# A change to a kernel

A Trainium2 kernel in raw Bass. Each change is traced through the code before it is run; then its result is given, and at the end why.

## The inputs

From the reference program:

~~~python
D_MODEL = 1024
BATCH = 1
SEQ = 256
DEPTH = 1
PLE_DIM = 256
HEAD_DIM = 64
NSA_HEADS = 8
NSA_KV_GROUPS = 2
NSA_GROUP_SIZE = NSA_HEADS // NSA_KV_GROUPS
NSA_CMP_LEN = 32
NSA_CMP_STRIDE = 16
NSA_SLC_BLOCK = 64
NSA_SLC_TOPK = 16
NSA_LOCAL_BLOCKS = 2
NSA_WINDOW = 512
DSA_HEADS = 8
IDX_HEADS = 8
IDX_DIM = 32
DSA_TOPK_MAX = 256
Q_BLOCK = 128
REL_BUCKETS = 32
REL_MAX_EXACT = 16
REL_MAX_DIST = 128
N_EXPERTS = 32
TOP_K = 4
D_FF = 1024
SWIGLU_LIMIT = 7.0
SWIGLU_ALPHA = 1.702
MOE_ROWS = 256
EPS = 1e-6
NEG_INF = -1e30
NSA_W = NSA_HEADS * HEAD_DIM
DSA_W = DSA_HEADS * HEAD_DIM
IN_SPLITS = (NSA_W, 6 * NSA_KV_GROUPS * HEAD_DIM, 3 * NSA_HEADS, DSA_W, DSA_W, DSA_W,
             IDX_HEADS * IDX_DIM, IDX_DIM, IDX_HEADS, D_MODEL, D_MODEL)
D_IN = sum(IN_SPLITS)
kernel_name = "hybrid_nsa_dsa_moe_block"
_drawn_inputs = setup_inputs
def setup_inputs(seed: int = 0) -> dict:
    key = jax.random.key(seed)
    ks = jax.random.split(key, 32)
    f32 = jnp.float32
    def nrm(k, shape, fan_in):
        return jax.random.normal(k, shape, f32) * (fan_in ** -0.5)
    def gain(k, shape):
        return 1.0 + 0.1 * jax.random.normal(k, shape, f32)
    L, dh = DEPTH, HEAD_DIM
    return {
        "x": jax.random.normal(ks[0], (BATCH, SEQ, D_MODEL), f32),
        "p": jax.random.normal(ks[1], (DEPTH, BATCH, SEQ, PLE_DIM), f32),
        "w_in": nrm(ks[2], (L, D_MODEL, D_IN), D_MODEL),
        "g_mix": gain(ks[3], (L, D_MODEL)),
        "g_q_nsa": gain(ks[4], (L, dh)),
        "g_k_nsa": gain(ks[5], (L, dh)),
        "g_q_dsa": gain(ks[6], (L, dh)),
        "g_k_dsa": gain(ks[7], (L, dh)),
        "pe_ck": 0.5 * jax.random.normal(ks[8], (L, NSA_CMP_LEN, dh), f32),
        "w_ck1": nrm(ks[9], (L, NSA_CMP_LEN, dh, dh), NSA_CMP_LEN * dh),
        "w_ck2": nrm(ks[10], (L, dh, dh), dh),
        "pe_cv": 0.5 * jax.random.normal(ks[11], (L, NSA_CMP_LEN, dh), f32),
        "w_cv1": nrm(ks[12], (L, NSA_CMP_LEN, dh, dh), NSA_CMP_LEN * dh),
        "w_cv2": nrm(ks[13], (L, dh, dh), dh),
        "w_branch_a": nrm(ks[14], (L, NSA_W, D_MODEL), NSA_W),
        "w_branch_b": nrm(ks[15], (L, DSA_W, D_MODEL), DSA_W),
        "w_out": nrm(ks[16], (L, D_MODEL, D_MODEL), D_MODEL),
        "rel_bias": 0.5 * jax.random.normal(ks[17], (REL_BUCKETS, NSA_HEADS + DSA_HEADS), f32),
        "g_ffn": gain(ks[18], (L, D_MODEL)),
        "w_router": nrm(ks[19], (L, D_MODEL, N_EXPERTS), D_MODEL),
        "b_router": 0.01 * jax.random.normal(ks[20], (L, N_EXPERTS), f32),
        "w_e1": nrm(ks[21], (L, N_EXPERTS, D_MODEL, 2 * D_FF), D_MODEL),
        "b_e1": 0.01 * jax.random.normal(ks[22], (L, N_EXPERTS, 2 * D_FF), f32),
        "w_e2": nrm(ks[23], (L, N_EXPERTS, D_FF, D_MODEL), D_FF),
        "b_e2": 0.01 * jax.random.normal(ks[24], (L, N_EXPERTS, D_MODEL), f32),
        "g_ple": gain(ks[25], (L, D_MODEL)),
        "w_ple": nrm(ks[26], (L, PLE_DIM, D_MODEL), PLE_DIM),
        "w_ple_gate": nrm(ks[27], (L, D_MODEL, D_MODEL), D_MODEL),
    }
def setup_inputs(seed=0):
    import zlib
    import numpy as np
    out = dict(_drawn_inputs(seed))
    spreads = {}
    factors = {'b_router': 2.967, 'b_e1': 8.0, 'b_e2': 8.0, 'g_ple': 3.34}
    for name, (base, spread) in spreads.items():
        noise = np.random.default_rng([zlib.crc32(name.encode()), seed]).standard_normal(out[name].shape)
        drawn = base * np.exp(spread * noise) if base else spread * noise
        out[name] = __import__('jax').numpy.asarray(drawn.astype(out[name].dtype))
    for name, factor in factors.items():
        out[name] = (out[name] * factor).astype(out[name].dtype)
    return out
~~~

## The kernel

This version passes the check below. Parts that the changes do not touch are left out, as marked.

~~~python
import math
from contextlib import ExitStack
import numpy as np
import concourse.bass as bass
from concourse import mybir
F32 = mybir.dt.float32
BF16 = mybir.dt.bfloat16
I32 = mybir.dt.int32
ALU = mybir.AluOpType
ACT = mybir.ActivationFunctionType
AX = mybir.AxisListType
P = 128
SEQ, DM = 256, 1024
TT = SEQ // P
KT = DM // P
DH, HEADS, GROUPS, HPG = 64, 8, 2, 4
CMP_LEN, CMP_STRIDE = 32, 16
NCMP = (SEQ - CMP_LEN) // CMP_STRIDE + 1
# ... lines 19 to 22 left out
NE, TOPK, DFF = 32, 4, 1024
LIMIT, ALPHA = 7.0, 1.702
EPS = 1e-6
NEG = -1e30
BLOCKED, TAKEN = -3e38, -3.4e38
PLE = 256
# ... lines 29 to 38 stand in the diff
O_NQ, O_KV, O_NG, O_DQ, O_DK, O_DV, O_IQ, O_IK, O_IW, O_GA = 0, 512, 1280, 1304, 1816, 2328, 2840, 3096, 3128, 3136
ZW = O_GA
CHUNKS = [(O_IQ, O_GA - O_IQ), (O_DQ, 512), (O_DK, 512), (O_NQ, 512), (O_KV, 512), (O_KV + 512, O_DQ - O_KV - 512),
          (O_DV, 512), (O_GA, 512), (O_GA + 512, 512), (O_GA + 1024, 512), (O_GA + 1536, 512)]
# ... lines 43 to 77 left out
def block_kernel(nc, io, out):
    ctx = ExitStack()
    with ctx:
        def sb(name, words):
            return ctx.enter_context(nc.sbuf_tensor(name, [P, words], F32))
        def sem(name):
            return ctx.enter_context(nc.semaphore(name))
        ring = sb("ring", PIECES * 4096)
        wbuf = sb("wbuf", 4 * 4096)
        xres = sb("xres", TT * DM)
        hT = sb("hT", KT * SEQ)
        gat = sb("gat", TT * 2 * DM)
        oT = sb("oT", 2 * 4 * SEQ)
        misc = sb("misc", 2000)
        ps = [ctx.enter_context(nc.psum_tensor(f"ps{b}", [P, 512], F32)) for b in range(8)]
        class Take:
            def __init__(self, t, at=0):
                self.t, self.at = t, at
            def __call__(self, *shape, parts=P, dt=F32):
                n = int(np.prod(shape))
                words = n if dt != BF16 else (n + 1) // 2
                ap = self.t[0:parts, self.at:self.at + words]
                self.at += words
                if dt != F32:
                    ap = ap.bitcast(dt)
                if len(shape) == 2:
                    ap = ap.rearrange("p (a b) -> p a b", a=shape[0])
                if len(shape) == 3:
                    ap = ap.rearrange("p (a b c) -> p a b c", a=shape[0], b=shape[1])
                assert self.at <= self.t.shape[1], (self.at, self.t.shape)
                return ap
# ... lines 109 to 115 left out
        ident, tri, ones, iota1 = m(128), m(128), m(128), m(2, 64)
# ... lines 117 to 119 left out
        wr, br = m(KT, NE), m(NE)
        rs, ssx = m(2), m(2)
        half = m(64)
        lgx, ex = m(TT, NE), m(TT, NE)
        Mb = m(TT, NE, dt=BF16)
        tri_ones = m(2, P, dt=BF16)
        top8, lg = m(TT, 8), m(TT, NE)
        sm2, cmax = m(TT, 2), m(1)
        cmaxi = m(1, dt=I32)
# ... lines 129 to 165 left out
        gffn = g0(RUN * P, parts=KT // RUN)
        tab, onehot, erow = g0(16, parts=BUCKETS + 1), g0(384, parts=BUCKETS + 1), g0(384, parts=16)
        ot0 = Take(oT)
# ... lines 169 to 172 left out
        wck1 = wbuf[:, 3 * 4096:3 * 4096 + 2048].rearrange("p (a l e) -> p a l e", a=2, l=16)
        L = ring[:, 22528:24576].rearrange("p (b h s) -> p b h s", b=4, h=2)
        hTv = hT[:, :].rearrange("p (k t) -> p k t", k=KT)
        x = xres[:, :].rearrange("p (t d) -> p t d", t=TT)
        gates = gat[:, :].rearrange("p (t n) -> p t n", t=TT)
        oTv = oT[:, :].rearrange("p (m j t) -> p m j t", m=2, j=4)
        wa = wbuf[:, 0:4096].rearrange("p (j n) -> p j n", j=4)
# ... lines 180 to 204 stand in the diff
        er_rep = nc.dram_tensor("rel_rows_repeated", [16, P, ERW], F32).ap()
        ld_const, ld_consts, ld_x, ld_xb, ld_small, ld_tab, ld_ck = (sem(n) for n in ("ld_const", "ld_consts", "ld_x", "ld_xb", "ld_small", "ld_tab", "ld_ck"))
        ld_w = [sem(f"ld_w{i}") for i in range(4)]
        ld_wab, ld_wo, ld_bias, st_er, st_rep, ld_route, ld_b1, ld_be2, ld_p, ld_ple, ld_ple_gate = (
            sem(n) for n in ("ld_wab", "ld_wo", "ld_bias", "st_er", "st_rep", "ld_route", "ld_b1", "ld_be2", "ld_p", "ld_ple", "ld_ple_gate"))
        piece = [sem(f"piece{i}") for i in range(NS)]
        gates_ready, zeroed, x_sq, x_rs, t_ps, t_ev, z_ps, z_ev = (
            sem(n) for n in ("gates_ready", "zeroed", "x_sq", "x_rs", "t_ps", "t_ev", "z_ps", "z_ev"))
        ikrep_ready, i_ps, i_rl, i_used, score_cut, selm_ready = (
            sem(n) for n in ("ikrep_ready", "i_ps", "i_rl", "i_used", "score_cut", "selm_ready"))
        n_var, n_rs, qn_ready = sem("n_var"), sem("n_rs"), sem("qn_ready")
        er_ps, er_sb = sem("er_ps"), sem("er_sb")
        zb_ready, h_ps, h_exp, hid_ready, kc_ps, kc_copied, v4_ready, kcn_ready = (
            sem(n) for n in ("zb_ready", "h_ps", "h_exp", "hid_ready", "kc_ps", "kc_copied", "v4_ready", "kcn_ready"))
        c_log, c_exp, c_ready = sem("c_log"), sem("c_exp"), sem("c_ready")
        s_ps, s_log, s_exp, s_prob, bd_ready, o_ps, o_ev = (
# ... lines 221 to 229 stand in the diff
                self.eng, self.s, self.n = eng, s, 0
            def __call__(self, ins):
                self.n += 1
                ins.then_inc(self.s, 1)
# ... lines 234 to 237 left out
        def expert_sems(tag):
            names = ("pieces_used", "s_ready", "sel_ready", "xe_ps", "xe_ready", "gc_ready", "lin_ready", "glu_ready", "sig_ready",
                     "act_ready", "at_ps", "at_ready", "wst_ps", "ws_ready", "wst_ready", "out_ready")
            return {n: sem(f"{n}_{tag}") for n in names}
        y_done, pl_ps, pl_ev, pt_ps, pt_ev = (sem(n) for n in ("y_done", "pl_ps", "pl_ev", "pt_ps", "pt_ev"))
        w1 = io["w_e1"][0].rearrange("e (q p r) n -> e q p r n", p=P, r=RUN)
        w2 = io["w_e2"][0].rearrange("e (h p r) n -> e h p r n", p=P, r=RUN2)
        first = dict(s=expert_sems("a"), piece=piece, col=0, visits=NE, pre=1)
        rest = dict(s=expert_sems("b"), piece=[sem(f"piece_b{i}") for i in range(NS)], col=NE, visits=(ROUNDS - 1) * NE, pre=0)
        def position(n):
            return n if n < PLE_AT else n + 1
# ... lines 249 to 255 stand in the diff
            else:
                eng.dma_start(slots[at].rearrange("p (r n) -> p r n", r=RUN2), w2[e, i - UP]).then_inc(signal, 16)
        def load_first(eng, n):
            eng_slot = position(n) % NS
            load(eng, n // PIECES, n % PIECES, eng_slot, piece[eng_slot])
        def rows_of(k):
            at = (k // RUN) * RUN * P + k % RUN
            return slice(at, at + RUN * P - RUN + 1, RUN)
        def expert_pe(te, a):
            s, col = a["s"], a["col"]
            mm, tr = nc.tensor.matmul, nc.tensor.transpose
            G, Lb, O, T = ps[0], ps[1], ps[2], ps[3]
            def gather(start=False):
                for k in range(KT):
                    if start and k % 4 == 0:
                        te.wait_ge(hp_ready, 3 + k // 4)
                    for t in range(TT):
                        for q in range(3):
# ... lines 274 to 284 stand in the diff
            if a is first:
                te.wait_ge(wt_ready, 1)
# ... lines 287 to 293 stand in the diff
                te.wait_ge(s["xe_ready"], it + 1)
                for i in range(UP):
                    at, landed = where(i)
                    te.wait_ge(a["piece"][at], landed)
                    for r in range(RUN):
                        k = RUN * i + r
                        for n in range(4):
                            l = mm((G, Lb)[n // 2][(n % 2) * SLOTS:(n % 2 + 1) * SLOTS, :], xeT[:, k, :],
                                   slots[at][:, r * 2 * DFF + n * 512:r * 2 * DFF + (n + 1) * 512], start=False, stop=k == KT - 1)
# ... lines 303 to 311 stand in the diff
                l.then_inc(s["wst_ps"], 1)
                te.wait_ge(s["s_ready"], it + 2)
                gather()
                te.wait_ge(s["wst_ready"], it + 2)
                te.wait_ge(s["act_ready"], it + 1)
                for j in range(4):
                    l = tr(T[:, j * P:(j + 1) * P], act[:, j:512:RUN2], ident)
                l.then_inc(s["at_ps"], 1)
                te.wait_ge(s["at_ready"], it + 1)
                te.wait_ge(s["xe_ready"], it + 2)
                for i in range(UP, PIECES):
                    at, landed = where(i)
                    te.wait_ge(a["piece"][at], landed)
                    for r in range(RUN2):
                        h = i - UP
                        for n in range(2):
                            l = mm(O[n * SLOTS:(n + 1) * SLOTS, :], actT[:, r, h * SLOTS:(h + 1) * SLOTS],
                                   slots[at][:, r * DM + n * 512:r * DM + (n + 1) * 512], start=h == 0 and r == 0, stop=h == 1 and r == RUN2 - 1)
# ... lines 330 to 346 stand in the diff
            n_max = largest(te) if a is first else None
            te.wait_ge(s["out_ready"], a["visits"] + 1)
            te.wait_ge(s["wst_ready"], a["visits"] + 1)
            scatter().then_inc(y_done, 1)
            return n_max
        def ple_pe(te):
            mm, tr = nc.tensor.matmul, nc.tensor.transpose
            te.wait_ge(ld_p, 16)
            for k in range(2):
                for t in range(TT):
                    l = tr(ps[3][:, k * SEQ + t * P:k * SEQ + (t + 1) * P], pin[:, t, k * P:(k + 1) * P], ident)
# ... lines 358 to 368 left out
        def ple_act(sc):
            sc.wait_ge(pt_ps, 1)
            nc.scalar.copy(pT, ps[3][:, :].rearrange("p (k t) -> p k t", k=2)).then_inc(pt_ev, 1)
            for i in range(4):
                sc.wait_ge(pl_ps, i + 1)
                nc.scalar.copy(pl[:, i // 2, (i % 2) * 512:(i % 2 + 1) * 512], ps[(0, 1, 3, 0)[i]][:, :]).then_inc(pl_ev, 1)
        def expert_act(sc, a):
            s = a["s"]
            if a is first:
                sc.wait_ge(s["wst_ps"], 1)
                nc.scalar.copy(wST, ps[3][:, 0:TT * P]).then_inc(s["wst_ready"], 1)
            def visit(it):
                sc.wait_ge(s["gc_ready"], it + 1)
                nc.scalar.activation(sg, gc, ACT.Sigmoid, scale=ALPHA).then_inc(s["sig_ready"], 1)
                sc.wait_ge(s["wst_ps"], it + (1 + a["pre"]))
                nc.scalar.copy(wST, ps[3][:, 0:TT * P]).then_inc(s["wst_ready"], 1)
                sc.wait_ge(s["at_ps"], it + 1)
                nc.scalar.copy(actT.rearrange("p j t -> p (j t)"), ps[3][:, :]).then_inc(s["at_ready"], 1)
                sc.wait_ge(s["pieces_used"], it * PIECES + PIECES)
                nc.scalar.copy(oe, ps[2][:, :]).then_inc(s["out_ready"], 1)
# ... lines 389 to 397 left out
        def expert_dve(ve, a):
# ... lines 399 to 404 left out
            def pick(e):
                d.tensor_copy(sel, idmod[0:96, e].to_broadcast([96, SLOTS])).then_inc(s["sel_ready"], 1)
            def take_rows():
                d.tensor_tensor(xeT, ps[2][:, :].rearrange("p (k c) -> p k c", k=KT), bc(gT[:, 16:24], SLOTS), ALU.mult).then_inc(s["xe_ready"], 1)
            if a is rest:
                d.memset(oe, 0.0).then_inc(s["out_ready"], 1)
                d.memset(wST, 0.0).then_inc(s["wst_ready"], 1)
                one_hot(slice(col, col + 1))
            if a is rest:
                ve.wait_ge(first["s"]["sel_ready"], NE + 1)
            pick(slice(0, 1))
            if a is first:
                ve.wait_ge(b1_cast, 2)
            ve.wait_ge(s["xe_ps"], 1)
            take_rows()
            with ve.Fori(0, a["visits"]) as it:
                one_hot(bass.ds(it + (col + 1), 1))
                for t in range(TT):
                    l = d.tensor_scalar(wS[:, t, :], iota1.rearrange("p a b -> p (a b)"), rank[:, t, bass.ds(it + col, 1)],
                                        Wt[:, t, bass.ds(it + col, 1)], ALU.is_equal, ALU.mult)
                l.then_inc(s["ws_ready"], 1)
                ve.wait_ge(s["pieces_used"], it * PIECES + UP)
                d.tensor_scalar(gc, ps[0][:, :], LIMIT, None, ALU.min).then_inc(s["gc_ready"], 1)
                d.tensor_scalar(lin, ps[1][:, :], LIMIT, -LIMIT, ALU.min, ALU.max).then_inc(s["lin_ready"], 1)
                ve.wait_ge(s["gc_ready"], it + 1)
                ve.wait_ge(s["lin_ready"], it + 1)
                d.scalar_tensor_tensor(lin, lin, 1.0, gc, ALU.add, ALU.mult).then_inc(s["glu_ready"], 1)
                ve.wait_ge(s["glu_ready"], it + 1)
                ve.wait_ge(s["sig_ready"], it + 1)
                d.tensor_tensor(act, lin, sg, ALU.mult).then_inc(s["act_ready"], 1)
# ... lines 435 to 442 stand in the diff
        with nc.Block() as block:
            @block.sync
            def _(sp):
                x_in = io["x"][0].rearrange("(t p) d -> p t d", p=P)
                sp.dma_start(x[:, :, 0:512], x_in[:, :, 0:512]).then_inc(ld_x, 16)
                sp.dma_start(x[:, :, 512:DM], x_in[:, :, 512:DM]).then_inc(ld_xb, 16)
                w_in = io["w_in"][0].rearrange("(k p) n -> p k n", p=P)
                for c, (o, n) in enumerate(CHUNKS):
# ... lines 451 to 459 left out
                    if c == 1:
# ... lines 461 to 470 left out
                        sp.dma_start(wr.rearrange("p (q r) n -> p q r n", r=RUN), io["w_router"][0].rearrange("(q p r) n -> p q r n", p=P, r=RUN)).then_inc(ld_route, 16)
                        sp.dma_start(br, io["b_router"].to_broadcast([P, NE])).then_inc(ld_route, 16)
# ... lines 473 to 482 left out
                for n in range(5):
                    load_first(sp, n)
                sp.wait_ge(pr_ps, 4)
# ... lines 486 to 497 stand in the diff
                        sp.wait_ge(used, PLE_AT - NS + 1)
                        sp.dma_start(wple, io["w_ple"][0].rearrange("(k p) n -> p k n", p=P)).then_inc(ld_ple, 16)
                        sp.dma_start(pin, io["p"][0, 0].rearrange("(t p) d -> p t d", p=P)).then_inc(ld_p, 16)
                    old = position(n) - NS
# ... lines 502 to 505 left out
                    load_first(sp, n)
                w_gate = io["w_ple_gate"][0].rearrange("(k p) n -> p k n", p=P)
                for i in range(2):
                    sp.wait_ge(used, position(NE * PIECES) + i - NS)
                    sp.dma_start(wple_g[i], w_gate[:, 4 * i:4 * i + 4]).then_inc(ld_ple_gate, 16)
                n_max = largest(sp)
                with sp.If(n_max > SLOTS):
                    sp.wait_ge(first["s"]["pieces_used"], NE * PIECES)
                    for i in range(PIECES):
                        load(sp, 0, i, REST_SLOTS[i], rest["piece"][REST_SLOTS[i]])
                    with sp.Fori(1, rest["visits"]) as it:
                        for i in range(PIECES):
                            sp.wait_ge(rest["s"]["pieces_used"], it * PIECES - PIECES + (i + 1))
# ... lines 519 to 525 stand in the diff
                ch = Chain(pool, pool_ch)
                g = nc.gpsimd
                ch(g.memset(half, -0.5))
                for a in (kZs, kZw):
# ... lines 530 to 537 left out
                def rsqrt(dst, src, scale, done):
                    ch(g.tensor_scalar(dst, src, scale, EPS, ALU.mult, ALU.add))
# ... lines 540 to 552 left out
                for n in range(2):
                    pool.wait_ge(n_var, n + 1)
                    rsqrt(v16, r16, 1.0 / DH, n_rs)
                    if n == 0:
                        pool.wait_ge(st_rep, 16)
                        pool.dma_start(bias, bass.AP(tensor=er_rep.tensor, offset=P - 1,
                                                     ap=[[ERW - 1, P], [P * ERW, 16], [1, SEQ]])).then_inc(ld_bias, 16)
# ... lines 560 to 571 left out
                for u in range(8):
# ... lines 573 to 577 left out
                    g.tensor_tensor(Bd[u % 2][:, :, 0:n], bias[:, 8 + 2 * j:10 + 2 * j, o:o + n], bm(selm[:, t, 0:n], 2),
                                    ALU.add).then_inc(bd_ready, 1)
                    if u == 7:
                        pool.wait_ge(n_var, 6)
                        rsqrt(ckr[0:NCMP, 0:2], ckr[0:NCMP, 2:4], 1.0 / DH, n_rs)
                for t in range(TT):
# ... lines 584 to 590 stand in the diff
                g.memset(oe[SLOTS + NE:2 * SLOTS, :], 0.0).then_inc(first["s"]["out_ready"], 1)
                pool.wait_ge(p_sq, 1)
                g.tensor_scalar(rs, ssx, 1.0 / DM, EPS, ALU.mult, ALU.add).then_inc(p_rs, 1)
                pool.wait_ge(p_rs, 1)
                g.tensor_tensor(rs, rs, half[:, 0:2], ALU.pow).then_inc(p_rs, 1)
            @block.scalar
            def _(sc):
                a = nc.scalar
                cst = io["consts"]
                sc.dma_start(ident, cst[:, 0:P]).then_inc(ld_const, 16)
# ... lines 601 to 603 left out
                def tjob(name):
# ... lines 605 to 610 left out
                    if kind == "G":
                        a.copy(gT, b[:, 0:24]).then_inc(t_ev, 1)
# ... lines 613 to 624 left out
                    elif kind in ("DQ", "NQ"):
                        q = qdT if kind == "DQ" else qaT
                        a.copy(q[:, :, tc], b[:, :].rearrange("p (j t) -> p j t", j=4)).then_inc(t_ev, 1)
                    elif kind == "DK":
                        v4 = b[:, :].rearrange("p (j t) -> p j t", j=4)
                        a.copy(kZd[0:DH, :, 0, tc], v4[0:DH])
                        a.copy(kZd[DH:P, :, 1, tc], v4[DH:P]).then_inc(t_ev, 1)
# ... lines 632 to 636 left out
                    elif kind == "R":
                        a.copy(rawT[:, :, :, tc], b[:, :].rearrange("p (a g t) -> p a g t", a=2, g=2)).then_inc(t_ev, 1)
                    elif kind == "PE":
                        a.copy(peT, b[:, 0:32].rearrange("p (a l) -> p a l", a=2)).then_inc(t_ev, 1)
# ... lines 641 to 644 left out
                    elif kind == "CS":
                        a.copy(csb, b[:, 0:2 * P].rearrange("p (t n) -> p t n", t=TT)).then_inc(t_ev, 1)
                    elif kind == "C":
                        a.copy(PcT[:, t], b[:, 0:2 * P].rearrange("p (a t) -> p a t", a=2)).then_inc(t_ev, 1)
                def stage_act(stage):
                    if stage.startswith("T:"):
                        tjob(stage)
                    elif stage == "HID":
                        sc.wait_ge(h_ps, 1)
                        a.activation(hsg, ps[7][0:DH, 0:60].rearrange("p (a n) -> p a n", a=2), ACT.Exp, scale=-1.0).then_inc(h_exp, 1)
# ... lines 655 to 661 left out
                for stage in ORDER:
                    if stage.startswith("T:"):
                        tjob(stage)
                    elif stage == "ER":
                        sc.wait_ge(er_ps, 1)
                        a.copy(erow, ps[6][0:16, 0:384]).then_inc(er_sb, 1)
# ... lines 668 to 691 left out
                def evac_p(u):
# ... lines 693 to 697 left out
                    a.copy(PT[:, u % 2, 0:2 * nb, :], ps[4 + n % 2][:, 0:2 * nb * P].rearrange("p (a t) -> p a t", t=P)).then_inc(t_ev, 1)
                def evac_o(u):
# ... lines 700 to 704 left out
                    a.copy(oTv[:, 1 if i < 8 else 0, j, t * P:(t + 1) * P], ps[6 + i % 2][:, 0:P]).then_inc(o_ev, 1)
                def late_copies(u):
                    for c, t, k in LATE_OF[u]:
                        if k == KT - 1:
# ... lines 709 to 711 left out
                            a.activation(gates[:, t, o:o + 512], ps[t][:, :], ACT.Copy, scale=rs[:, t:t + 1]).then_inc(z_ev, 1)
# ... lines 713 to 735 left out
                def merged_copy(n):
# ... lines 737 to 739 left out
                    a.copy(hTv[:, k0:k0 + 4, t * P:(t + 1) * P], ps[4 + k % 2][:, :].rearrange("p (k t) -> p k t", k=4)).then_inc(t_ev, 1)
                def x_copy(n):
                    k = NT + 4 + n
                    sc.wait_ge(t_ps, k + 1)
                    if n == 0:
                        sc.wait_ge(wo_ps, 2)
                    t, k0 = n // 2, 4 * (n % 2)
                    a.copy(xT[t][:, k0:k0 + 4, :], ps[4 + k % 2][:, :].rearrange("p (k t) -> p k t", k=4)).then_inc(t_ev, 1)
                def hi(t):
                    sc.wait_ge(f_rs, t + 1)
                    for n in range(2):
                        c = slice(n * 512, (n + 1) * 512)
                        a.activation(hp[:, 0, t, c], x[:, t, c], ACT.Copy, scale=rs[:, t:t + 1]).then_inc(h0_ready, 1)
                def mid(t):
                    for n in range(2):
                        sc.wait_ge(xr_ready, 2 * t + n + 1)
                        c = slice(n * 512, (n + 1) * 512)
                        a.copy(hp[:, 1, t, c], xr[t][:, c]).then_inc(h0_ready, 1)
# ... lines 758 to 760 left out
                for q in range(3):
                    sc.dma_start(b1f[q * NE:(q + 1) * NE, :], io["b_e1"][0]).then_inc(ld_b1, 16)
                merged_copy(3)
                def b1_part(i, rows):
                    sc.wait_ge(b1_sub, i + 2)
                    a.copy(b1p[rows], b1f[rows]).then_inc(b1_cast, 1)
# ... lines 767 to 769 left out
                b1_part(0, slice(0, 2 * NE))
                mid(0)
                x_copy(2)
                b1_part(1, slice(NE, 2 * NE))
                x_copy(3)
                hi(1)
                mid(1)
                sc.wait_ge(lg_ready, 1)
# ... lines 778 to 785 stand in the diff
                        l = a.activation(x3T[:, k, t * P:(t + 1) * P], ps[2 * t][:, k * P:(k + 1) * P], ACT.Copy, scale=gT[:, 8 + k:9 + k])
                    l.then_inc(p_act, 1)
                sc.wait_ge(p_rs, 2)
                for i, (t, n, w_) in enumerate(GATED):
                    sc.wait_ge(g_ps, i + 1)
                    if i >= 2:
                        sc.wait_ge(o_ready, i - 1)
                    a.activation(sgate[:, i % 2, 0:w_], ps[4 + i % 4][:, 0:w_], ACT.Sigmoid, scale=rs[:, t:t + 1]).then_inc(g_sig, 1)
            @block.vector
            def _(ve):
# ... lines 796 to 803 left out
                def norm_sq(n):
# ... lines 805 to 808 left out
                    d.tensor_reduce(r16[:, :, 0:h], sq[:, :, 0:h * DH].rearrange("p t (h e) -> p t h e", h=h), AX.X, ALU.add).then_inc(n_var, 1)
# ... lines 810 to 920 left out
                for u in range(NU + 2):
# ... lines 922 to 949 left out
                    if u < NU:
                        ve.wait_ge(dve_ch, top)
                        d.tensor_scalar(nmx[:, u % 4, :], mx[:, u % 4, :], -1.0, None, ALU.mult).then_inc(s_log, 1)
# ... lines 953 to 967 left out
                    if u == KEYS_AT:
# ... lines 969 to 973 left out
                        d.tensor_reduce(ckr[0:NCMP, 2:4], kcq[0:NCMP], AX.X, ALU.add).then_inc(n_var, 1)
                    if u == NORMED_AT:
                        ve.wait_ge(n_rs, 6)
                        ch(d.tensor_tensor(kcq[0:NCMP], kc, bc(ckr[0:NCMP, 0:2], DH), ALU.mult))
                        d.tensor_tensor(kcs[0:NCMP], kcq[0:NCMP], bm(gqk[0:NCMP, 1, :], 2), ALU.mult).then_inc(kcn_ready, 1)
# ... lines 979 to 982 left out
                for i in range(4):
# ... lines 984 to 988 left out
                    d.tensor_tensor(merged[:, t, n:n + 512], mtmp[:, 0, :], mtmp[:, 1, :], ALU.add).then_inc(pr_used, 1)
# ... lines 990 to 992 left out
                def b1_first():
                    ve.wait_ge(ld_b1, 48)
                    d.tensor_copy(b1p, b1f).then_inc(b1_sub, 1)
                    ve.wait_ge(b1_sub, 1)
                def b1_rest(i, rows):
                    if i:
                        ve.wait_ge(b1_cast, i)
                    d.tensor_tensor(b1f[rows], b1f[rows], b1p[rows], ALU.subtract).then_inc(b1_sub, 1)
                ve.wait_ge(ld_route, 32)
                d.tensor_tensor(wr, wr, bc(gT[:, 16:24], NE), ALU.mult).then_inc(wr_ready, 1)
                def add(i):
                    t, c = i // 2, slice((i % 2) * 512, (i % 2 + 1) * 512)
                    ve.wait_ge(wo_ps, i + 1)
                    d.tensor_tensor(x[:, t, c], ps[(i + 2) % 4][:, :], x[:, t, c], ALU.add).then_inc(x2_ready, 1)
                def square(i):
                    t, c = i // 2, slice((i % 2) * 512, (i % 2 + 1) * 512)
                    ve.wait_ge(x2_ready, i + 1)
                    l = d.tensor_tensor_reduce(out=xr[t][:, c], in0=x[:, t, c], in1=x[:, t, c], scale=1.0 / DM,
                                               scalar=EPS if i % 2 == 0 else sm2[:, t, 0:1],
                                               op0=ALU.mult, op1=ALU.add, accum_out=sm2[:, t, 0:1] if i % 2 == 0 else ssx[:, t:t + 1])
# ... lines 1013 to 1016 left out
                def remainder(t, n):
                    c = slice(n * 512, (n + 1) * 512)
                    ve.wait_ge(h0_ready, 4 * t + n + 1)
                    d.scalar_tensor_tensor(xr[t][:, c], x[:, t, c], rs[:, t:t + 1], hp[:, 0, t, c], ALU.mult, ALU.subtract).then_inc(xr_ready, 1)
                def last_part(t, n):
                    c = slice(n * 512, (n + 1) * 512)
                    ve.wait_ge(h0_ready, 4 * t + 2 + n + 1)
# ... lines 1024 to 1030 stand in the diff
                    d.tensor_scalar(Mb[:, t, :], lgx[:, t, :], (BLOCKED + TAKEN) / 2, None, ALU.is_lt).then_inc(m_ready, 1)
                add(0)
                square(0)
                add(1)
                square(1)
                b1_first()
                b1_rest(0, slice(0, 2 * NE))
                remainder(0, 0)
                remainder(0, 1)
                add(2)
                square(2)
                b1_rest(1, slice(NE, 2 * NE))
                last_part(0, 0)
                last_part(0, 1)
                add(3)
                square(3)
                choose(0)
                remainder(1, 0)
                choose(1)
# ... lines 1050 to 1056 stand in the diff
                l.then_inc(first["s"]["s_ready"], 1)
                last_part(1, 0)
                last_part(1, 1)
                for t in range(TT):
                    l = d.tensor_scalar(lgx[:, t, :], lg[:, t, :], top8[:, t, 0:1], None, ALU.subtract)
                l.then_inc(lg_ready, 1)
                ve.wait_ge(rt_exp, 1)
# ... lines 1064 to 1078 stand in the diff
                ve.wait_ge(y_done, 1)
# ... lines 1080 to 1108 stand in the diff
                te.wait_ge(ld_const, 16 * 4)
                def tbank(n):
                    if n >= 2:
                        te.wait_ge(t_ev, n - 1)
                    return ps[4 + n % 2]
                def tjob(name):
# ... lines 1115 to 1118 left out
                    if kind == "G":
                        tr(b[:, 0:16], grow, ident[0:16, 0:16])
# ... lines 1121 to 1140 left out
                    elif kind == "R":
                        te.wait_ge(dup_ready, 1)
# ... lines 1143 to 1163 left out
                for stage in ORDER:
# ... lines 1165 to 1180 left out
                    elif stage == "ER":
                        te.wait_ge(ld_tab, 48)
                        mm(ps[6][0:16, 0:384], tab, onehot, start=True, stop=True).then_inc(er_ps, 1)
# ... lines 1184 to 1250 left out
                def late(c, t, k):
# ... lines 1252 to 1295 left out
                def w_out(i, ks=range(KT)):
# ... lines 1297 to 1300 left out
                    for k in ks:
                        l = mm(ps[(i + 2) % 4][:, :], hTv[:, k, t * P:(t + 1) * P], wo[:, k, n:n + 512], start=k == 0, stop=k == KT - 1)
                    if ks[-1] == KT - 1:
                        l.then_inc(wo_ps, 1)
                def x_rows(n):
                    te.wait_ge(x2_ready, n + 1)
                    half_rows(x, n, 4 + n, rows_of)
# ... lines 1308 to 1314 stand in the diff
                branch(1)
                branch(2)
                merged_rows(0)
                merged_rows(1)
# ... lines 1319 to 1327 left out
                w_out(2, range(3, KT))
                te.wait_ge(wr_ready, 1)
# ... lines 1330 to 1332 left out
                router(0, range(4))
                w_out(3, range(6, KT))
                router(0, range(4, KT))
# ... lines 1336 to 1355 stand in the diff
                    if i == 4:
                        te.wait_ge(g_sig, 1)
                    for k in range(KT):
                        if k % 4 == 0:
                            te.wait_ge((p_act, p_dve)[k // 4], t + 1)
                        l = mm(ps[4 + i % 4][:, 0:w_], x3T[:, k, t * P:(t + 1) * P], wple_g[k // 4][:, k % 4, n:n + w_], start=k == 0, stop=k == KT - 1)
                    l.then_inc(g_ps, 1)
# ... lines 1363 to 1403 left out
~~~

## The check

Each version is built for the chip and then run in the instruction-level simulator with its race detector on. The run must end, and the outputs must be finite and agree with the reference within bounds. A version can fail by a data race, a semaphore race, a deadlock, NaN or inf, wrong values, a read of memory that it has not written, or a refusal by the build. The simulator fills memory that was never written with NaN and refuses most reads of bytes that still belong to an earlier tile.

## Change 1, to the kernel above

~~~diff
--- before.py
+++ after.py
@@ -29,10 +29,12 @@
 SLOTS = 64
 ROUNDS = SEQ // SLOTS
 PIECES = 6
-PLE_AFTER = 12
-NS = 9
+PLE_AFTER = 15
+NS = 10
+ROUND = 5
 PLE_AT = PLE_AFTER * PIECES
-REST_SLOTS = [0, 1, 2, 3, 6, 7]
+REST_SLOTS = [0, 1, 2, 5, 6, 7]
+GATE_SLOTS = [(NE * PIECES + 1 + i) % NS for i in range(2)]
 UP = 4
 RUN = 2
 RUN2 = 4
@@ -180,25 +182,27 @@
         wb = wbuf[:, 4096:8192].rearrange("p (j n) -> p j n", j=4)
         wo = wbuf[:, 8192:16384].rearrange("p (k n) -> p k n", k=KT)
         merged, mtmp = xn, sq
-        slots = [ring[:, i * 4096:(i + 1) * 4096] for i in range(5)] + [wbuf[:, i * 4096:(i + 1) * 4096] for i in range(3)] + [ring[:, 5 * 4096:6 * 4096]]
-        wple_g = [slots[i].rearrange("p (k n) -> p k n", k=4) for i in (4, 5)]
+        slots = [ring[:, i * 4096:(i + 1) * 4096] for i in range(5)] + [wbuf[:, i * 4096:(i + 1) * 4096] for i in range(4)] + [ring[:, 5 * 4096:6 * 4096]]
+        wple_g = [slots[i].rearrange("p (k n) -> p k n", k=4) for i in GATE_SLOTS]
         ple_slot = Take(slots[PLE_AT % NS])
         wple, pin, pT = ple_slot(2, DM), ple_slot(TT, PLE), ple_slot(2, SEQ)
-        v = Take(wbuf, 12288)
-        xeT, actT, oe = v(KT, SLOTS), v(4, P), v(512)
-        wS, wST = v(TT, P), v(TT * P)
+        v = Take(xres)
+        oe, xeT = v(512), v(KT, SLOTS)
+        actT, wS, wST = v(4, P), v(TT, P), v(TT * P)
+        Wt = misc[:, P:3 * P].rearrange("p (t n) -> p t n", t=TT)
+        v = Take(oT)
+        gc, sg, lin = v(512), v(512), v(512)
+        act = lin
         rank = v(TT, ROUNDS * NE + 1)
-        Wt = v(TT, ROUNDS * NE)
-        v = Take(oT)
-        gc, sg, lin, act = v(512), v(512), v(512), v(512)
         hp = gat[:, 0:3072].bitcast(BF16).rearrange("p (q t d) -> p q t d", q=3, t=TT)
         b1p = gat[0:96, 3072:4096].bitcast(BF16)
         b1f = oT[0:96, :]
-        tmp = Take(slots[8])
+        tmp = Take(slots[NS - 1])
         xr = [tmp(DM), tmp(DM)]
         xT = [hTv[:, :, 0:P], tmp(KT, P)]
         pl = hT[:, :].rearrange("p (t d) -> p t d", t=TT)
         x3T = ring[:, 0:KT * SEQ].rearrange("p (k t) -> p k t", k=KT)
+        x3 = ring[:, KT * SEQ:KT * SEQ + TT * DM].rearrange("p (t d) -> p t d", t=TT)
         xn3, sgate = xn, sq
         ERW = 384
         er_dram = nc.dram_tensor("rel_rows", [16, ERW], F32).ap()
@@ -221,9 +225,9 @@
             sem(n) for n in ("s_ps", "s_log", "s_exp", "s_prob", "bd_ready", "o_ps", "o_ev"))
         pr_ps, pr_used, mg_ready, wo_ps, x2_ready, f_sq, f_rs = (
             sem(n) for n in ("pr_ps", "pr_used", "mg_ready", "wo_ps", "x2_ready", "f_sq", "f_rs"))
-        rt_ps, lg_ready, rt_exp, m_ready, rk_ps, wr_ready, wt_ready, hp_ready, b1_sub, b1_cast, ranks_taken, xr_ready, dup_ready, h0_ready, oe_zero = (
+        rt_ps, lg_ready, rt_exp, m_ready, rk_ps, wr_ready, wt_ready, hp_ready, b1_sub, b1_cast, ranks_taken, x2_taken, xr_ready, dup_ready, h0_ready, oe_zero = (
             sem(n) for n in ("rt_ps", "lg_ready", "rt_exp", "m_ready", "rk_ps", "wr_ready", "wt_ready",
-                             "hp_ready", "b1_sub", "b1_cast", "ranks_taken", "xr_ready", "dup_ready", "h0_ready", "oe_zero"))
+                             "hp_ready", "b1_sub", "b1_cast", "ranks_taken", "x2_taken", "xr_ready", "dup_ready", "h0_ready", "oe_zero"))
         dve_ch, pool_ch, act_ch = sem("dve_chain"), sem("pool_chain"), sem("act_chain")
         class Chain:
             def __init__(self, eng, s):
@@ -249,7 +253,7 @@
         def place(g, j, i, late):
             at = PIECES * j + i + late
             first_uses = 1 - (late and at % NS == PLE_AT % NS)
-            return at % NS, g * 32 + 16 * (at // NS + first_uses)
+            return at % NS, g * (16 * ROUND * PIECES // NS) + 16 * (at // NS + first_uses)
         def load(eng, e, i, at, signal):
             if i < UP:
                 eng.dma_start(slots[at].rearrange("p (r n) -> p r n", r=RUN), w1[e, i]).then_inc(signal, 16)
@@ -274,11 +278,11 @@
                             l = mm(O[:, k * SLOTS:(k + 1) * SLOTS], hp[:, q, t, rows_of(k)], S[:, t, :],
                                    start=t == 0 and q == 0, stop=t == TT - 1 and q == 2)
                 l.then_inc(s["xe_ps"], 1)
-            def scatter(start=False):
+            def scatter():
                 for t in range(TT):
                     for n in range(2):
                         h = slice(n * SLOTS, (n + 1) * SLOTS)
-                        l = mm(ps[4 + 2 * t + n][:, :], wST[h, t * P:(t + 1) * P], oe[h, :], start=start, stop=False, skip_group_check=True)
+                        l = mm(ps[4 + 2 * t + n][:, :], wST[h, t * P:(t + 1) * P], oe[h, :], start=False, stop=False, skip_group_check=True)
                 return l
             te.wait_ge(s["s_ready"], 1)
             gather(a is first)
@@ -287,7 +291,7 @@
                 for t in range(TT):
                     l = tr(T[:, t * P:(t + 1) * P], Wt[:, t, :], ident)
                 l.then_inc(s["wst_ps"], 1)
-            def visit(it, where, start=False):
+            def visit(it, where):
                 te.wait_ge(s["sel_ready"], it + 1)
                 for n in range(4):
                     mm((G, Lb)[n // 2][(n % 2) * SLOTS:(n % 2 + 1) * SLOTS, :], sel, b1p[:, n * 512:(n + 1) * 512], start=True, stop=False)
@@ -303,9 +307,7 @@
                     l.then_inc(s["pieces_used"], 1)
                 te.wait_ge(s["out_ready"], it + 1)
                 te.wait_ge(s["wst_ready"], it + 1)
-                if start:
-                    te.wait_ge(ranks_taken, 1)
-                scatter(start)
+                scatter()
                 te.wait_ge(s["ws_ready"], it + 1)
                 for t in range(TT):
                     l = tr(T[:, t * P:(t + 1) * P], wS[:, t, :], ident)
@@ -330,17 +332,16 @@
                     l.then_inc(s["pieces_used"], 1)
             if a is first:
                 te.wait_ge(b1_cast, 2)
-                def three(g, late, start=False):
-                    for j in range(3):
-                        visit(g * 3 + j, lambda i: place(g, j, i, late), start=start and j == 0)
-                three(0, 0, True)
-                with te.Fori(1, PLE_AFTER // 3) as g:
-                    three(g, 0)
+                def five(g, late):
+                    for j in range(ROUND):
+                        visit(g * ROUND + j, lambda i: place(g, j, i, late))
+                with te.Fori(0, PLE_AFTER // ROUND) as g:
+                    five(g, 0)
                 ple_pe(te)
-                with te.Fori(PLE_AFTER // 3, NE // 3) as g:
-                    three(g, 1)
-                for j in range(NE % 3):
-                    visit(NE - NE % 3 + j, lambda i: place(NE // 3, j, i, 1))
+                with te.Fori(PLE_AFTER // ROUND, NE // ROUND) as g:
+                    five(g, 1)
+                for j in range(NE % ROUND):
+                    visit(NE - NE % ROUND + j, lambda i: place(NE // ROUND, j, i, 1))
             else:
                 with te.Fori(0, a["visits"]) as it:
                     visit(it, lambda i: (REST_SLOTS[i], it * 16 + 16))
@@ -435,8 +436,8 @@
                 ve.wait_ge(s["xe_ps"], it + 2)
                 take_rows()
                 pick(bass.ds(it + 1, 1) if a is first else bass.ds((it + 1) % NE, 1))
-        x3_ready, p_sq, p_rs, p_ps, p_act, p_dve, g_ps, g_sig, g_used, o_ready, st_out = (
-            sem(n) for n in ("x3_ready", "p_sq", "p_rs", "p_ps", "p_act", "p_dve", "g_ps", "g_sig", "g_used", "o_ready", "st_out"))
+        x3_ready, x3_right, p_sq, p_rs, p_ps, p_act, p_dve, g_ps, g_sig, g_used, o_ready, st_out = (
+            sem(n) for n in ("x3_ready", "x3_right", "p_sq", "p_rs", "p_ps", "p_act", "p_dve", "g_ps", "g_sig", "g_used", "o_ready", "st_out"))
         def largest(eng):
             eng.wait_ge(ranks_taken, 1)
             return eng.value_load(cmaxi[0:1, 0:1], min_val=0, max_val=SEQ)
@@ -486,12 +487,15 @@
                 load_first(sp, 5)
                 load_first(sp, 6)
                 sp.wait_ge(wo_ps, 4)
+                load_first(sp, 7)
+                load_first(sp, 8)
+                sp.wait_ge(x2_taken, 1)
+                sp.wait_ge(xr_ready, 2)
                 for n in range(2):
                     sp.dma_start(oe[n * SLOTS:n * SLOTS + NE, :], io["b_e2"][0][:, n * 512:(n + 1) * 512]).then_inc(ld_be2, 16)
-                load_first(sp, 7)
                 sp.wait_ge(rt_ps, 2)
                 sp.wait_ge(hp_ready, 4)
-                load_first(sp, 8)
+                load_first(sp, 9)
                 used = first["s"]["pieces_used"]
                 for n in range(NS, NE * PIECES):
                     if n == PLE_AT:
@@ -519,7 +523,7 @@
                             load(sp, it % NE, i, REST_SLOTS[i], rest["piece"][REST_SLOTS[i]])
                 for i, (t, n, w_) in enumerate(GATED):
                     sp.wait_ge(o_ready, i + 1)
-                    sp.dma_start(out[0, t * P:(t + 1) * P, n:n + w_], x[:, t, n:n + w_]).then_inc(st_out, 16)
+                    sp.dma_start(out[0, t * P:(t + 1) * P, n:n + w_], x3[:, t, n:n + w_]).then_inc(st_out, 16)
                 sp.wait_ge(st_out, 16 * len(GATED))
             @block.gpsimd
             def _(pool):
@@ -584,7 +588,8 @@
                     pool.wait_ge(f_sq, t + 1)
                     g.tensor_tensor(rs[:, t:t + 1], ssx[:, t:t + 1], half[:, 0:1], ALU.pow).then_inc(f_rs, 1)
                     pool.wait_ge(f_rs, t + 1)
-                pool.wait_ge(wo_ps, 4)
+                pool.wait_ge(x2_taken, 1)
+                pool.wait_ge(xr_ready, 2)
                 g.memset(oe[NE:SLOTS, :], 0.0).then_inc(oe_zero, 1)
                 pool.wait_ge(ld_be2, 32)
                 pool.wait_ge(oe_zero, 1)
@@ -778,8 +783,12 @@
                 a.activation(ex, lgx, ACT.Exp).then_inc(rt_exp, 1)
                 n_max = largest(sc)
                 expert_act(sc, first)
+                sc.wait_ge(y_done, 1)
                 with sc.If(n_max > SLOTS):
                     expert_act(sc, rest)
+                    sc.wait_ge(y_done, 2)
+                for t in range(TT):
+                    a.copy(x3[:, t, 512:DM], ps[5 + 2 * t][:, :]).then_inc(x3_right, 1)
                 for t in range(TT):
                     sc.wait_ge(p_ps, 2 * t + 1)
                     for k in range(4):
@@ -1024,7 +1033,7 @@
                     d.tensor_tensor(hp[:, 2, t, c], xr[t][:, c], hp[:, 1, t, c], ALU.subtract).then_inc(hp_ready, 1)
                 def choose(t):
                     ve.wait_ge(rt_ps, t + 1)
-                    ch(d.scalar_tensor_tensor(lg[:, t, :], ps[6 + t][:, 0:NE], rs[:, t:t + 1], br, ALU.mult, ALU.add))
+                    ch(d.scalar_tensor_tensor(lg[:, t, :], ps[2 + t][:, 0:NE], rs[:, t:t + 1], br, ALU.mult, ALU.add))
                     ch(d.max(top8[:, t, :], lg[:, t, :]))
                     ch(d.memset(top8[:, t, TOPK:8], -TAKEN))
                     ch(d.match_replace(lgx[:, t, :], top8[:, t, :], lg[:, t, :], TAKEN))
@@ -1050,7 +1059,7 @@
                 remainder(1, 1)
                 ve.wait_ge(m_ready, 2)
                 ve.wait_ge(rk_ps, 1)
-                ch(d.scalar_tensor_tensor(rank[:, :, 0:NE], ps[7][:, P:P + TT * NE].rearrange("p (t e) -> p t e", t=TT), 1.0, Mb, ALU.add, ALU.mult))
+                ch(d.scalar_tensor_tensor(rank[:, :, 0:NE], ps[0][:, 0:TT * NE].rearrange("p (t e) -> p t e", t=TT), 1.0, Mb, ALU.add, ALU.mult))
                 i1 = iota1[:, 0, :]
                 for t in range(TT):
                     l = d.tensor_scalar(S[:, t, :], i1, rank[:, t, 0:1], None, ALU.is_equal)
@@ -1064,15 +1073,15 @@
                 ch(d.tensor_tensor(ex, ex, Mb, ALU.mult))
                 ch(d.tensor_reduce(sm2[:, :, 0], ex, AX.X, ALU.add))
                 ch(d.reciprocal(sm2[:, :, 1], sm2[:, :, 0]))
+                ve.wait_ge(rk_ps, 2)
+                ch(d.tensor_reduce(cmax, ps[3][:, 0:NE], AX.X, ALU.max))
+                d.tensor_copy(cmaxi, cmax).then_inc(ranks_taken, 1)
                 for t in range(TT):
                     l = d.tensor_scalar(Wt[:, t, :].rearrange("p (r e) -> p r e", r=ROUNDS), bm(ex[:, t, :], ROUNDS), sm2[:, t, 1:2], None, ALU.mult)
                 l.then_inc(wt_ready, 1)
                 for t in range(TT):
                     for r in range(1, ROUNDS):
                         d.tensor_scalar(rank[:, t, r * NE:(r + 1) * NE], rank[:, t, 0:NE], float(-SLOTS * r), None, ALU.add)
-                ve.wait_ge(rk_ps, 2)
-                ch(d.tensor_reduce(cmax, ps[6][:, P:P + NE], AX.X, ALU.max))
-                d.tensor_copy(cmaxi, cmax).then_inc(ranks_taken, 1)
                 ve.wait_ge(ranks_taken, 1)
                 expert_dve(ve, first)
                 n_max = largest(ve)
@@ -1080,29 +1089,27 @@
                 with ve.If(n_max > SLOTS):
                     expert_dve(ve, rest)
                     ve.wait_ge(y_done, 2)
-                def add_y(i):
-                    t, n = i // 2, (i % 2) * 512
-                    d.tensor_tensor(x[:, t, n:n + 512], x[:, t, n:n + 512], ps[4 + i][:, :], ALU.add).then_inc(x3_ready, 1)
+                def take_y(t):
+                    d.tensor_copy(x3[:, t, 0:512], ps[4 + 2 * t][:, :]).then_inc(x3_ready, 1)
                 def gained(t):
                     ve.wait_ge(p_ps, 2 * t + 2)
                     d.tensor_tensor(x3T[:, 4:KT, t * P:(t + 1) * P], ps[2 * t + 1][:, :].rearrange("p (k t) -> p k t", k=4),
                                     bc(gT[:, 12:16], P), ALU.mult).then_inc(p_dve, 1)
-                add_y(0)
-                add_y(1)
-                add_y(2)
+                take_y(0)
+                take_y(1)
                 gained(0)
-                add_y(3)
                 gained(1)
-                ve.wait_ge(x3_ready, 4)
-                for t in range(TT):
-                    l = d.tensor_tensor_reduce(out=xn3[:, t, :], in0=x[:, t, :], in1=x[:, t, :], scale=1.0, scalar=0.0,
+                ve.wait_ge(x3_ready, 2)
+                ve.wait_ge(x3_right, 2)
+                for t in range(TT):
+                    l = d.tensor_tensor_reduce(out=xn3[:, t, :], in0=x3[:, t, :], in1=x3[:, t, :], scale=1.0, scalar=0.0,
                                                op0=ALU.mult, op1=ALU.add, accum_out=ssx[:, t:t + 1])
                 l.then_inc(p_sq, 1)
                 for i, (t, n, w_) in enumerate(GATED):
                     ve.wait_ge(g_sig, i + 1)
                     d.tensor_tensor(sgate[:, i % 2, 0:w_], sgate[:, i % 2, 0:w_], pl[:, t, n:n + w_], ALU.mult).then_inc(g_used, 1)
                     ve.wait_ge(g_used, i + 1)
-                    d.tensor_tensor(x[:, t, n:n + w_], x[:, t, n:n + w_], sgate[:, i % 2, 0:w_], ALU.add).then_inc(o_ready, 1)
+                    d.tensor_tensor(x3[:, t, n:n + w_], x3[:, t, n:n + w_], sgate[:, i % 2, 0:w_], ALU.add).then_inc(o_ready, 1)
             @block.tensor
             def _(te):
                 mm, tr = nc.tensor.matmul, nc.tensor.transpose
@@ -1308,7 +1315,7 @@
                 def router(t, ks):
                     te.wait_ge(t_ev, NT + 4 + 2 * t + (ks[-1] // 4 + 1))
                     for k in ks:
-                        l = mm(ps[6 + t][:, 0:NE], xT[t][:, k, :], wr[:, k, :], start=k == 0, stop=k == KT - 1)
+                        l = mm(ps[2 + t][:, 0:NE], xT[t][:, k, :], wr[:, k, :], start=k == 0, stop=k == KT - 1)
                     if ks[-1] == KT - 1:
                         l.then_inc(rt_ps, 1)
                 branch(0)
@@ -1336,20 +1343,26 @@
                 x_rows(3)
                 router(1, range(4))
                 router(1, range(4, KT))
+                def take_x2(t):
+                    for n in range(2):
+                        l = mm(ps[4 + 2 * t + n][:, :], ident, x[:, t, n * 512:(n + 1) * 512], start=True, stop=False, skip_group_check=True)
+                    l.then_inc(x2_taken, 1)
+                take_x2(0)
                 te.wait_ge(m_ready, 2)
-                rk = ps[7][:, P:P + 2 * NE]
+                rk = ps[0][:, 0:2 * NE]
                 mm(rk[:, 0:2 * NE], tri_ones[:, 0, :], Mb.rearrange("p t e -> p (t e)"), start=True, stop=False, skip_group_check=True)
                 mm(rk[:, NE:2 * NE], tri_ones[:, 1, :], Mb[:, 0, :], start=False, stop=True, skip_group_check=True).then_inc(rk_ps, 1)
                 for t in range(TT):
-                    l = mm(ps[6][:, P:P + NE], tri_ones[:, 1, :], Mb[:, t, :], start=t == 0, stop=t == TT - 1)
+                    l = mm(ps[3][:, 0:NE], tri_ones[:, 1, :], Mb[:, t, :], start=t == 0, stop=t == TT - 1)
                 l.then_inc(rk_ps, 1)
+                take_x2(1)
                 n_max = expert_pe(te, first)
                 with te.If(n_max > SLOTS):
                     expert_pe(te, rest)
                 def x3_rows(t, m_):
-                    te.wait_ge(x3_ready, 2 * t + m_ + 1)
+                    te.wait_ge((x3_ready, x3_right)[m_], t + 1)
                     for k in range(4):
-                        l = tr(ps[2 * t + m_][:, k * P:(k + 1) * P], x[:, t, (4 * m_ + k) * P:(4 * m_ + k + 1) * P], ident)
+                        l = tr(ps[2 * t + m_][:, k * P:(k + 1) * P], x3[:, t, (4 * m_ + k) * P:(4 * m_ + k + 1) * P], ident)
                     l.then_inc(p_ps, 1)
                 def gate(i):
                     t, n, w_ = GATED[i]
~~~

### Trace

1. The diff in order.
- Constants: `NS` 9→10, `PLE_AFTER` 12→15, `ROUND = 5`, new `REST_SLOTS` and `GATE_SLOTS`.
- Layout: slot 8 is `wbuf[12288:16384]` and slot 9 is ring piece 5. `oe, xeT, actT, wS, wST` move into `xres`, `Wt` into `misc[128:384]`, `rank` into `oT`. `act` aliases `lin`, and `x3` is `ring[2048:4096]`.
- Semaphores `x2_taken` and `x3_right` are added. `place` is rescaled.
- `scatter` loses `start` and the `ranks_taken` wait. The loops go by five.
- SP and Pool take new waits before `oe`, with loads 7, 8 and 9 rearranged.
- ACT and DVE copy banks 4–7 to `x3`. The router moves to banks 2 and 3, the rank matmul to bank 0, the counts to bank 3.
- `take_x2` puts x into banks 4–7.

2. Slot arithmetic. A round is 30 pieces, 3 turns of 10 slots, so 48 per `g`.
- g=0, j=0, i=0: slot 0, value 16.
- g=3 (late), first piece 90: at=1, slot 1, value 144+16=160. Slot 1 held positions 1, 11, ..., 91, ten loads, 160.
- Same round, at=10: slot 0, 144+16·(1+0)=160. Positions 0..80 give nine loads and position 100 the tenth, since position 90 signals `ld_ple`.
- Tail, `NE % ROUND` = 2: visits 30 and 31. Last piece 191 has at=12, slot 2, 288+32=320. Positions 2..192 are twenty loads, 320. Slot 0 at at=10: 304, nineteen loads.

Visits sum to 15+15+2=32, and the counts agree.

3. PLE and gate slots. `PLE_AT`=90 is slot 0, last used at position 80, and the wait `PLE_AT - NS + 1` is 81. The content is 2048+512+512=3072 words of 4096. Gate loads sit at positions 193 and 194, slots 3 and 4; earlier holders 183 and 184 are pieces 182 and 183, and the waits are 183 and 184. `GATE_SLOTS` gives [3, 4]. The reuse waits at lines 502–505 are left out; the printed `old = position(n) - NS` follows `NS`.

4. First loads. Pieces 7 and 8 cover `wbuf[8192:16384]`, which is `wo`. Both follow `wo_ps` 4, the end of all `w_out` matmuls. Piece 9 covers `xr` and `xT[1]`; `rt_ps` 2 ends the router's reads and `hp_ready` 4 ends the `xr` reads. Slot 8 shares no space with expert scratch.

5. Is x overwritten while read? The scratch sizes are 512+512+512+256+256=2048, exactly `xres`.
- `oe` covers `x[:, 0, 0:512]`. Its readers are `x_rows` and `take_x2(0)` on PE, `square` and `remainder(0, *)` on DVE, and `hi(0)` on ACT. SP and Pool both wait `x2_taken` 1 and `xr_ready` 2. Each remainder waited on `h0_ready` 1 or 2, so `hi(0)` is covered. Matmuls complete in program order by the Trainium skill's TensorE page.
- `xeT` is written after `xe_ps` 1, a gather behind both `take_x2` calls.
- `wS` is written by DVE after that wait, and DVE did `remainder(1, *)` earlier.
- `wST` is written by ACT after `wst_ps` 1, which PE gives after `wt_ready` and `take_x2(1)`. `actT` comes later still.

Every write finds x finished with.

6. Does `rank` collide with `b1f`? `rank` is words 1536..1793 of `oT`, and `b1f` is all 2048 words on 96 partitions. ACT's `b1_part(1, ...)` reads it. The rank write waits `rk_ps` 1. PE issues that matmul after `router(1, range(4,KT))`, which waits `t_ev` NT+8, the increment of `x_copy(3)`. ACT runs `x_copy(3)` after `b1_part(1, ...)`, and its queue is FIFO. DVE's own subtracts precede. The write of `gc` retains `b1_cast` 2. Column 128, read at the last one-hot of the rest phase, lies in words that `oT` already held. No race here.

7. `act = lin`. The next visit's `lin` write waits `pieces_used` at (it+1)·6+4. PE gives that after visit it's transposes of `act`. In-place multiply is elementwise and follows `glu_ready`. Safe.

8. `Wt` over `misc[128:384]`. Taking `ident, tri, ones` in order puts it over `tri` and `ones`; the `Take` origin is left out. `tri_ones` is separate. Printed late code uses `ident`, `iota1` and `tri_ones`, none of them in this range if the origin is 0. The makers of `tri_ones` are left out, but the rank matmuls that consume it finish before `rk_ps` 2, which now precedes the write of `Wt`.

9. PSUM banks.
- Router 0 in bank 2: `add(0)` finished, `x2_ready` 1. Router 1 in bank 3: `x2_ready` 2. Rank in bank 0: `add(2)` precedes `x_rows(3)`'s wait of 4.
- Counts in bank 3 follow `m_ready` 2, hence `choose(1)`.
- Could the transposes of `Wt` into bank 3 overtake the `cmax` read? The reduction now precedes `wt_ready`, which PE waits on. That move replaces the removed `ranks_taken` wait.
- The gather into bank 2 follows `s_ready`, after `choose(0)`. Bank 0 is rewritten after `sel_ready` 1, issued after the rank read.
- `take_x2(0)` hits banks 4 and 5 after all four `x_copy` reads. Banks 6 and 7 were last read by `evac_o`, upstream of the branches through `oTv`.

10. Accumulation. Each `take_x2` matmul has `start=True` over a full bank and 128 partitions, so bits are set everywhere. All scatters use `start=False` and add on top. No other printed matmul enters banks 4–7 until the gates; `ple_act` evacuates banks 0, 1 and 3. The identity product is fp32, so x survives.

11. Tail. `x3` and `x3T` fill slot 0 exactly, 2048+2048. The last slot-0 piece is read before `y_done`, and DVE and ACT both wait for 1, or 2 in the rest branch. PE cannot reach 2 without them, so the waits are distinct. DVE copies banks 4 and 6, ACT banks 5 and 7. `x3_rows(t, m_)` waits the matching semaphore t+1, and DVE's square waits both at 2. Gate 0 rewrites bank 4 after `x3_ready` 1; gate 1 into bank 5 follows ACT's `p_act`. `xn` and `sq` cannot lie in slot 0, since pieces 0–4 are already being loaded while `merged` and `mtmp` are used. Output DMAs read `x3` after `o_ready`.

12. Deadlock. SP now waits for `x2_taken` before the `oe` load and piece 9. PE reaches `take_x2(0)` without either; Pool's waits come from PE and DVE. Semaphores grow by four, to roughly 155.

13. Weighing. The riskiest new access is the `oe` DMA onto live x, closed by `x2_taken` 1 with `xr_ready` 2. The rank write over `b1f` is next, closed through `t_ev` NT+8. What stays open is only in unprinted users of `tri`, `ones` and the slot reuse lines. The forecast is a pass.

Verdict before the run: it passes the check (chance of passing: 82 in 100).

### Result

The version failed with a data race.

~~~text
RaceCondition: Single-core race (core 0)
READ(misc) without proper synchronization with prior op WRITE(misc) which is DVE instruction #419, but this READ is only synchronized with DVE instructions through #418.
Prior Instruction I-1888 : DVE TensorScalarPtr out=[dt.float32@misc_set+128:[[2000, 128], [1, 128]]] in=[dt.float32@misc_set+1245:[[2000, 128], [0, 4], [1, 32]], dt.float32@misc_set+1550:[[2000, 128], [1, 1]]] op0=AluOpType.mult reverse0=False op1=AluOpType.bypass reverse1=False apply_transpose=False is_tensor_scalar_addr=False is_scalar_tensor_tensor=False is_tensor_tensor_scan=False negate_second_output=False 
Current Instruction I-1920 : DVE TensorScalarPtr out=[dt.float32@xres_set+1536:[[2048, 128], [1, 128]]] in=[dt.float32@misc_set+384:[[2000, 128], [1, 128]], dt.float32@oT_set:R[DVE_tmp_1925][[2048, 128], [1, 1]], dt.float32@misc_set:R[DVE_tmp_1931][[2000, 128], [1, 1]]] op0=AluOpType.is_equal reverse0=False op1=AluOpType.mult reverse1=False apply_transpose=False is_tensor_scalar_addr=False is_scalar_tensor_tensor=False is_tensor_tensor_scan=False negate_second_output=False 
~~~

## Why change 1 failed

Another version passed the same check. Against the failing version:

~~~diff
--- before.py
+++ after.py
@@ -1081,8 +1081,8 @@
                 l.then_inc(wt_ready, 1)
                 for t in range(TT):
                     for r in range(1, ROUNDS):
-                        d.tensor_scalar(rank[:, t, r * NE:(r + 1) * NE], rank[:, t, 0:NE], float(-SLOTS * r), None, ALU.add)
-                ve.wait_ge(ranks_taken, 1)
+                        l = d.tensor_scalar(rank[:, t, r * NE:(r + 1) * NE], rank[:, t, 0:NE], float(-SLOTS * r), None, ALU.add)
+                ch(l)
                 expert_dve(ve, first)
                 n_max = largest(ve)
                 ve.wait_ge(y_done, 1)
~~~

The fault is a missing self-wait on DVE. `d.tensor_copy(cmaxi, cmax).then_inc(ranks_taken, 1)` used to be the last DVE instruction before `ve.wait_ge(ranks_taken, 1)`. That wait therefore also covered the writes of `Wt` and of the later `rank` columns. The change moves the copy above both, and the wait stays below them.

The message gives the rest. I-1888 is the first `Wt` write, at `misc_set+128`, DVE instruction #419. DVE is known complete only through #418, likely the `cmaxi` copy. I-1920 is the first `wS` operation at `xres_set+1536`, which reads `Wt[:, t, bass.ds(it + col, 1)]`. `wt_ready` is waited on by PE, not by DVE. `xe_ps` 1 comes from a gather that PE issues before its `wt_ready` wait, so it brings nothing newer.

In the repair, `ch(l)` puts the chain increment on the last `rank` write. Likely it then waits there, since the rest of `Chain` is left out. This is real ordering over all earlier DVE writes. Dropping the other wait costs nothing, as `largest` has its own.

The deciding rule behind the message: a DVE read after a DVE write of the same bytes needs a wait or an explicit drain between them. The Trainium skill's VectorE page also says DRAIN does not make this safe, but it measured that one intervening DVE op removes the stale read. Several stand between here, so on that evidence only the checker objects (not run on a chip).

The trace in hindsight. Step 9 went wrong. It noticed the moved reduction and wrote "That move replaces the removed `ranks_taken` wait". It tested only PE against the `cmax` read in bank 3. It never asked whether the retained `ve.wait_ge(ranks_taken, 1)` still did its old work on DVE.

The printed hunk shows otherwise. `Wt` and the `rank` columns are now written after the `ranks_taken` increment, and `expert_dve` reads `Wt` in its first `wS` operation with no printed DVE wait on a later DVE instruction. The first of the new `rank` columns, column `NE`, is first read by the last `one_hot` of the first phase, after DVE has waited on its own `gc_ready`. Following `Wt` from its write to `wS`, through `pick`, `b1_cast`, `xe_ps`, `take_rows` and `one_hot`, would have exposed this before the run.

Step 8 followed only the old readers under `Wt`, not its new write against its own DVE reader. Step 13's list of open places, confined to unprinted lines, was therefore too short. The slot values 160, 304 and 320 in step 2 and the scratch sum of 2048 in step 5 recount correctly. The bank and `x` overwrite arguments also hold on the printed lines.

To carry over. When an instruction that increments a semaphore moves earlier on its own engine, list every write that now follows it and check whether a later wait on that semaphore was what covered those writes for same-engine reads.
